# A change to a kernel

A Trainium2 kernel in Tile. Each change is traced through the code before it is run; then its result is given, and at the end why.

## The inputs

From the reference program:

~~~python
D_MODEL = 1024
BATCH = 1
SEQ = 512
DEPTH = 2
GLA_HEADS = 4
GLA_DK = 64
GLA_DV = 128
GLA_RANK = 16
GLA_TAU = 16.0
GLA_CHUNK = 64
DIFF_HEADS = 4
DIFF_DH = 64
DIFF_DV = 2 * DIFF_DH
Q_BLOCK = 128
A_QK = GLA_HEADS * GLA_DK
A_V = GLA_HEADS * GLA_DV
B_QK = DIFF_HEADS * 2 * DIFF_DH
B_V = DIFF_HEADS * DIFF_DV
EVEN_IN = 2 * A_QK + 2 * A_V + GLA_RANK + 2 * B_QK + B_V
EVEN_MIX = A_V + B_V
DIL_PATTERNS = ((128, 1), (512, 4), (2048, 16))
DIL_GROUPS = 3
DIL_HEADS = 4
DIL_DH = 128
ODD_IN = DIL_GROUPS * 3 * DIL_HEADS * DIL_DH
ODD_MIX = DIL_HEADS * DIL_DH
D_FF = 2816
CONV_W = 3
EPS = 1e-6
N_EVEN = (DEPTH + 1) // 2
N_ODD = DEPTH // 2
kernel_name = "hybrid_gla_diffattn_dilated_convffn"
_drawn_inputs = setup_inputs
def setup_inputs(seed: int = 0) -> dict:
    key = jax.random.key(seed)
    ks = iter(jax.random.split(key, 32))
    nrm = lambda shape, scale: jax.random.normal(next(ks), shape, jnp.float32) * scale
    gain = lambda shape: 1.0 + nrm(shape, 0.02)
    return {
        "x": nrm((BATCH, SEQ, D_MODEL), 1.0),
        "norm_mix": gain((DEPTH, D_MODEL)),
        "norm_ffn": gain((DEPTH, D_MODEL)),
        "ev_w_in": nrm((N_EVEN, D_MODEL, EVEN_IN), D_MODEL ** -0.5),
        "ev_w_a2": nrm((N_EVEN, GLA_RANK, A_QK), GLA_RANK ** -0.5),
        "ev_b_a": nrm((N_EVEN, A_QK), 0.1),
        "ev_gla_gain": gain((N_EVEN, GLA_DV)),
        "ev_dq_gain": gain((N_EVEN, DIFF_DH)),
        "ev_dk_gain": gain((N_EVEN, DIFF_DH)),
        "ev_lq1": nrm((N_EVEN, DIFF_DH), 0.1),
        "ev_lk1": nrm((N_EVEN, DIFF_DH), 0.1),
        "ev_lq2": nrm((N_EVEN, DIFF_DH), 0.1),
        "ev_lk2": nrm((N_EVEN, DIFF_DH), 0.1),
        "ev_diff_gain": gain((N_EVEN, DIFF_DV)),
        "ev_w_out": nrm((N_EVEN, EVEN_MIX, D_MODEL), EVEN_MIX ** -0.5),
        "od_w_in": nrm((N_ODD, D_MODEL, ODD_IN), D_MODEL ** -0.5),
        "od_q_gain": gain((N_ODD, DIL_DH)),
        "od_k_gain": gain((N_ODD, DIL_DH)),
        "od_w_out": nrm((N_ODD, ODD_MIX, D_MODEL), ODD_MIX ** -0.5),
        "ffn_w_up": nrm((DEPTH, D_MODEL, 2 * D_FF), D_MODEL ** -0.5),
        "ffn_conv_w": nrm((DEPTH, CONV_W, 1, 2 * D_FF), CONV_W ** -0.5),
        "ffn_conv_b": nrm((DEPTH, 2 * D_FF), 0.01),
        "ffn_w_down": nrm((DEPTH, D_FF, D_MODEL), D_FF ** -0.5),
    }
def setup_inputs(seed=0):
    import zlib
    import numpy as np
    out = dict(_drawn_inputs(seed))
    spreads = {}
    factors = {'norm_ffn': 3.058,
     'ev_b_a': 3.018,
     'ev_gla_gain': 6.433,
     'ev_dq_gain': 4.656,
     'ev_dk_gain': 5.064,
     'ev_lq1': 6.298,
     'ev_lk1': 8.0,
     'ev_diff_gain': 4.884,
     'od_q_gain': 8.0,
     'od_k_gain': 8.0,
     'ffn_conv_b': 6.316,
     'ev_lq2': 8.0,
     'ev_lk2': 8.0}
    for name, (base, spread) in spreads.items():
        noise = np.random.default_rng([zlib.crc32(name.encode()), seed]).standard_normal(out[name].shape)
        drawn = base * np.exp(spread * noise) if base else spread * noise
        out[name] = __import__('jax').numpy.asarray(drawn.astype(out[name].dtype))
    for name, factor in factors.items():
        out[name] = (out[name] * factor).astype(out[name].dtype)
    return out
~~~

## The kernel

This version passes the check below.

~~~python
import heapq
from contextlib import ExitStack
import numpy as np
import concourse.bass as bass
import concourse.tile as tile
from concourse import mybir
from concourse._compat import with_exitstack
F32 = mybir.dt.float32
F32R = mybir.dt.float32r
I32 = mybir.dt.int32
AF = mybir.ActivationFunctionType
ALU = mybir.AluOpType
AX = mybir.AxisListType
PSUM = bass.MemoryType.PSUM
P = 128
S = 512
D = 1024
DC = D // P
NT = S // P
DFF = 2816
NF = DFF // P
EPS = 1e-6
NEG = -1e30
C_ID, C_LT, C_SM = 0, P, 2 * P
C_KEEP = C_SM + 8
C_E0, C_E1, C_B, C_SU, C_W0, C_W1, C_W2, C_MC, C_MB, C_MC2, C_MD = (C_KEEP + i * P for i in range(11))
C_N = C_MD + P
def constants():
    i = np.arange(P)
    col, row = i[None, :], i[:, None]
    same = (row // 64) == (col // 64)
    c = np.zeros((P, C_N), np.float32)
    c[:, C_ID:C_ID + P] = np.eye(P)
    c[:, C_E0:C_E0 + P] = np.where((col < 64) & (row <= col), -1 / 16, 0)
    c[:, C_E1:C_E1 + P] = np.where(col < 64, np.where((row > col) & (row < 64), 1 / 16, 0),
                                   np.where((row >= 64) & (row <= col), -1 / 16, 0))
    c[:, C_B:C_B + P] = np.where(same & (row <= col), 1 / 16, 0)
    c[:, C_SU:C_SU + P] = np.where(row > col, 1 / 16, 0)
    c[:, C_MC:C_MC + P] = np.where(col > row, NEG, 0)
    trow, tcol = (4 * (v % 32) + v // 32 for v in (row, col))
    c[:, C_MC2:C_MC2 + P] = np.where(tcol > trow, NEG, 0)
    c[:, C_MB:C_MB + P] = np.where(tcol < trow, NEG, 0)
    c[:, C_MD:C_MD + P] = np.where((row % 4 == col % 4) & (col <= row), 0, NEG)
    c[:, C_LT:C_LT + P] = np.where(row <= col, 1, 0)
    c[:, C_SM + 0] = 1 / 16
    c[:, C_SM + 1] = np.where(i < 64, 1 / 16, 0)
    c[:, C_SM + 2] = np.where(i < 64, 1, 0)
    c[:, C_SM + 3] = np.where(i < 64, 0.125, 0)
    c[:, C_SM + 4] = np.where(i < 64, 0, 0.125)
    c[:, C_SM + 5] = 1.0
    c[:, C_SM + 6] = EPS
    return c
GROUPS = ((0, 8), (8, 8), (16, 6))
LEAD = 2
HOME = 64
def weight_slabs():
    slabs = []
    def tok(w, c0, n):
        nk = 2 if n == 512 else 4
        slabs.extend((w, 0, k * P, nk, c0, n) for k in range(0, DC, nk))
    def ffn(i):
        for gi, (f0, n) in enumerate(GROUPS):
            for j in range(f0 + (gi > 0), f0 + n + (gi < 2)):
                slabs.extend(("ffn_w_up", i, 0, DC, half + j * P, P) for half in (0, DFF))
            slabs.extend(("ffn_w_down", i, f0 * P, n, c * P, P) for c in range(DC))
    for c0, n in ((2576, 512), (1552, 512), (2064, 512), (0, 512), (1280, 272), (512, 512), (1024, 256)):
        tok("ev_w_in", c0, n)
    for r0 in (512, 0):
        slabs.extend(("ev_w_out", 0, r0, 4, c0, 256) for c0 in range(0, D, 256))
    ffn(0)
    for g, kind in ((0, 0), (0, 1), (1, 0), (1, 1), (2, 0), (2, 1), (0, 2), (1, 2), (2, 2)):
        tok("od_w_in", g * 1536 + kind * 512, 512)
    slabs.extend(("od_w_out", 0, 0, 4, c0, 256) for c0 in range(0, D, 256))
    ffn(1)
    return slabs
def lay_out(a):
    def cols(v):
        return np.moveaxis(v.reshape(*v.shape[:-1], -1, P), -1, 0).reshape(P, -1)
    two = [np.tile(a[k], 2) for k in ("ev_dq_gain", "ev_dk_gain")]
    one = [a[k] for k in ("ev_gla_gain", "ev_diff_gain", "od_q_gain", "od_k_gain")]
    conv = np.concatenate([a["ffn_conv_w"][:, :, 0], a["ffn_conv_b"][:, None]], axis=1)
    weights = [a[w][i, r0:r0 + nk * P, c0:c0 + n].reshape(nk, P, n).transpose(1, 0, 2).ravel()
               for w, i, r0, nk, c0, n in weight_slabs()]
    return {
        "xT": a["x"][0].T.reshape(DC, P, S),
        "weights": np.concatenate(weights),
        "prm": np.concatenate([cols(v) for v in [a["norm_mix"], a["norm_ffn"]] + one + two] + [cols(conv)], axis=1),
        "lqk": np.stack([a[k] for k in ("ev_lq1", "ev_lk1", "ev_lq2", "ev_lk2")]).reshape(1, 4, 64),
        "wa2": np.concatenate([a["ev_w_a2"][0], a["ev_b_a"].reshape(1, -1)]),
        "consts": constants(),
    }
@with_exitstack
def trunk_kernel(ctx: ExitStack, tc: tile.TileContext, x, weights, params, lqks, w_a2, consts, out):
    nc = tc.nc
    V, A, G, T = nc.vector, nc.scalar, nc.gpsimd, nc.tensor
    per = ctx.enter_context(tc.tile_pool(name="per", bufs=1))
    wp = ctx.enter_context(tc.tile_pool(name="wp", bufs=2))
    sm = ctx.enter_context(tc.tile_pool(name="sm", bufs=4))
    tmp = ctx.enter_context(tc.tile_pool(name="tmp", bufs=2))
    ps = ctx.enter_context(tc.tile_pool(name="ps", bufs=8, space=PSUM))
    dr = ctx.enter_context(tc.tile_pool(name="dr", bufs=1, space=bass.MemoryType.DRAM))
    ctx.enter_context(tc.manual_schedule(engines={T.engine}))
    def bank():
        return ps.tile([P, 512], F32, name="bank")
    LN_EXP = "natural_log_exp_and_others"
    A.preload_act_table_set(LN_EXP)
    cst = per.tile([P, HOME * 5], F32, name="cst")[:, :C_KEEP]
    ident = cst[:, C_ID:C_ID + P]
    ones = cst[:, C_SM + 5:C_SM + 6]
    def con(c0, n=P):
        return cst[:, c0:c0 + n]
    SLAB = 1088
    slabs = []
    off = 0
    for _, _, _, a, _, b in weight_slabs():
        slabs.append((weights[off:off + P * a * b].rearrange("(p n) -> p n", p=P), a, b))
        off += P * a * b
    loaded = []
    def load_next():
        src, a, b = slabs[len(loaded)]
        n = a * b
        raw = wp.tile([P, SLAB], F32, name="raw", bufs=3)
        hi = wp.tile([P, SLAB], F32R, name="hi", bufs=3)
        lo = wp.tile([P, SLAB], F32R, name="lo", bufs=3)
        cut = n if loaded else n // 2
        for c0 in range(0, n, cut):
            c1 = min(n, c0 + cut)
            nc.sync.dma_start(raw[:, c0:c1], src[:, c0:c1])
            r = A.activation(hi[:, c0:c1], raw[:, c0:c1], AF.Copy)
            if not loaded:
                tc.keep_in_program_order(r)
            V.tensor_tensor(out=lo[:, c0:c1], in0=raw[:, c0:c1], in1=hi.bitcast(F32)[:, c0:c1], op=ALU.subtract)
        v = [t[:, :n].rearrange("p (a b) -> p a b", a=a) for t in (hi, lo)]
        loaded.append(v)
    used = [0]
    def slab():
        i = used[0]
        used[0] += 1
        while len(loaded) < min(i + 3, len(slabs)):
            load_next()
        return loaded[i]
    xT = per.tile([P, DC, S], F32, name="xT")
    hhi = per.tile([P, DC, S], F32R, name="hhi")
    hlo = per.tile([P, DC, S], F32R, name="hlo")
    def split(hi, lo, src, gain):
        if gain is None:
            A.activation(hi, src, AF.Copy)
            V.tensor_tensor(out=lo, in0=src, in1=hi.bitcast(F32), op=ALU.subtract)
        else:
            A.activation(hi, src, AF.Copy, scale=gain)
            V.scalar_tensor_tensor(out=lo, in0=src, scalar=gain, in1=hi.bitcast(F32), op0=ALU.mult, op1=ALU.subtract)
    def rsqrt(dst, ss, scale, work=None):
        shape = list(dst.shape)
        a, y, u = work or (sm.tile(shape, F32, name=f"rs_{x}{shape[1]}") for x in "ayu")
        V.tensor_scalar(a, ss, scale, EPS, ALU.mult, ALU.add)
        A.activation(y, a, AF.Ln)
        A.activation(y, y, AF.Exp, scale=-0.5)
        V.tensor_tensor(out=u, in0=y, in1=y, op=ALU.mult)
        V.scalar_tensor_tensor(out=u, in0=u, scalar=-0.5, in1=a, op0=ALU.mult, op1=ALU.mult)
        V.scalar_tensor_tensor(out=dst, in0=u, scalar=1.5, in1=y, op0=ALU.add, op1=ALU.mult)
    def to_h(c, gain):
        split(hhi[:, c], hlo[:, c], xT[:, c], gain[:, c:c + 1])
    sqacc = [None]
    def sumsq(c, first):
        if first:
            sqacc[0] = per.tile([P, S], F32, name="sqacc", tag="row", bufs=1)
            tc.keep_in_program_order(A.activation(sqacc[0], xT[:, c], AF.Square))
        else:
            sq = tmp.tile([P, S], F32, name="sq")
            A.activation(sq, xT[:, c], AF.Square)
            V.tensor_tensor(out=sqacc[0], in0=sqacc[0], in1=sq, op=ALU.add)
    class Rstd:
        def __init__(self):
            self.r, self.pb, self.i = None, None, 0
        def add(self, views):
            if self.i == 0:
                self.pb = bank()
            for v in views:
                T.matmul(self.pb[:, self.i:self.i + 1], v, ones, start=(self.i == 0), stop=(self.i == NT - 1))
                self.i += 1
            if self.i == NT:
                self.r = per.tile([P, NT], F32, name="rstd4", bufs=2)
                rsqrt(self.r, self.pb[:, :NT], 1.0 / D)
    def rstd_rows():
        pb = bank()
        T.matmul(pb, ones.to_broadcast([P, P]), sqacc[0], start=True, stop=True)
        bc = per.tile([P, S], F32, name="rstd_bc", tag="row", bufs=1)
        a, y, u = (tmp.tile([P, S], F32, name="qn", bufs=3) for _ in range(3))
        rsqrt(bc, pb, 1.0 / D, (a, y, u))
        return bc
    prm = per.tile([P, 38], F32, name="prm")
    gmix = [prm[:, 8 * i:8 * i + 8] for i in range(2)]
    gffn = [prm[:, 16 + 8 * i:24 + 8 * i] for i in range(2)]
    g_gla = prm[:, 32:33]
    g_diff = prm[:, 33:34]
    g_odd = prm[:, 34:35]
    g_dqk = prm[:, 36:37]
    conv = per.tile([P, 2, 4, 2 * NF], F32, name="conv")
    lam = per.tile([P, 40], F32, name="lam")[:, 0:1]
    def masked(out, sc, mask, nm):
        V.tensor_tensor_reduce(out=out, in0=sc, in1=mask, scale=-1.0, scalar=3e38, op0=ALU.add, op1=ALU.min,
                               accum_out=nm)
    now = [0.0]
    events = []
    count = [0]
    def at(delay, fn, tag):
        count[0] += 1
        heapq.heappush(events, (now[0] + delay, count[0], tag, fn))
    def fire():
        while events and events[0][0] <= now[0]:
            heapq.heappop(events)[3]()
    def pe(us):
        now[0] += us
    def run(steps):
        for us in steps:
            pe(us)
            fire()
    def drain(tag):
        while any(e[2] == tag for e in events):
            e = heapq.heappop(events)
            now[0] = max(now[0], e[0])
            e[3]()
    PASS = 0.216 / 512
    def tok_gemm(n, lhs, evict, before=None):
        ps = [bank() for _ in range(NT)]
        nsl = 4 if n == 512 else 2
        kper = DC // nsl
        for s in range(nsl):
            whi, wlo = slab()
            if before is not None:
                before(s)
            for t in range(NT):
                for k in range(kper):
                    kc = s * kper + k
                    for j, (a, b) in enumerate(((hhi, whi), (hlo, whi), (hhi, wlo))):
                        T.matmul(ps[t][:, :n], lhs(a[:, kc], t), b[:, k, :n],
                                 start=(kc == 0 and j == 0), stop=(kc == DC - 1 and j == 2))
                if s == nsl - 1:
                    evict(t, ps[t])
                yield 3 * kper * n * PASS
    def nat(v, t):
        return v[:, t * P:(t + 1) * P]
    def feat_gemm(nk, ncol, rhi, rlo, evict):
        whi, wlo = slab()
        for d in range(ncol // P):
            ps = bank()
            for k in range(nk):
                for j, (w, r) in enumerate(((whi, rhi), (wlo, rhi), (whi, rlo))):
                    T.matmul(ps, w[:, k, d * P:(d + 1) * P], r(k), start=(k == 0 and j == 0),
                             stop=(k == nk - 1 and j == 2))
            evict(d, ps)
            yield 3 * nk * 512 * PASS
    def add_x(d, ps):
        V.tensor_tensor(out=xT[:, d], in0=xT[:, d], in1=ps, op=ALU.add)
    def heads(v, n=4):
        return v.rearrange("p (h d) -> p h d", h=n)
    def norm_scale(src, nh, r=None):
        sq = tmp.tile([P, S], F32, name="sq")
        if r is None:
            V.tensor_tensor(out=sq, in0=src, in1=src, op=ALU.mult)
        else:
            A.activation(sq, src, AF.Square, scale=r)
        ss = sm.tile([P, nh], F32, name=f"ss{nh}")
        V.tensor_reduce(out=ss, in_=heads(sq, nh), axis=AX.X, op=ALU.add)
        rr = sm.tile([P, nh], F32, name=f"rr{nh}")
        rsqrt(rr, ss, nh / 512)
        if r is not None:
            V.tensor_scalar(rr, rr, r, None, ALU.mult)
        return rr
    def transposes(src):
        pt = bank()
        for h in range(4):
            T.transpose(pt[:, h * P:(h + 1) * P], src[:, h * P:(h + 1) * P], ident)
        pe(0.43)
        return heads(pt)
    def qk_evict(dst, gain, nh, r, tag, then=None, put=None):
        def f(t, ps):
            rr = norm_scale(ps, nh, r(t))
            qn = tmp.tile([P, S], F32, name="qn", bufs=3)
            V.tensor_tensor(out=heads(qn, nh), in0=heads(ps, nh),
                            in1=rr.unsqueeze(2).to_broadcast([P, nh, 512 // nh]), op=ALU.mult)
            def tr():
                pt = transposes(qn)
                to = dst[:, :, t * P:(t + 1) * P]
                if put is not None:
                    to, pt = put(dst, t), pt.rearrange("p h (t l) -> p h t l", t=NT)
                if gain is None:
                    A.activation(to, pt, AF.Copy)
                else:
                    A.activation(to, pt, AF.Copy, scale=gain)
                if then is not None:
                    then(t)
            at(6.5 + t, tr, tag)
        return f
    def scaled(dst, r, c0=0, n=512, then=None):
        def f(t, ps):
            A.activation(dst[:, t, c0:c0 + n], ps[:, :n], AF.Copy, scale=r(t))
            if then is not None:
                then(t)
        return f
    rs4 = Rstd()
    def r0(t):
        return rs4.r[:, t:t + 1]
    with tc.tile_pool(name="m0", bufs=1) as m0, tc.tile_pool(name="t0", bufs=2) as t0:
        def t8(name, dt=F32):
            return m0.tile([P, 4, 512], dt, name=name, tag="t8", bufs=8)
        def t2(shape, name):
            return t0.tile(shape, F32, name=name, tag="t2", bufs=9)
        wide = m0.tile([P, 4 * P], F32, name="wide")
        tri = m0.tile([P, 4, P], F32R, name="tri")
        lqk, tr4 = t2([P, 4, 64], "lqk"), t2([P, 4, P], "tr4")
        def load_params():
            L = nc.sync
            L.dma_start(cst, consts[:, :C_KEEP])
            L.dma_start(tr4, consts[:, C_E0:C_W0].rearrange("p (a b) -> p a b", a=4))
            L.dma_start(wide, consts[:, C_W0:C_MC + P])
            L.dma_start(lqk, lqks.to_broadcast([P, 4, 64]))
            L.dma_start(conv.rearrange("p i q c -> p (i q c)"), params[:, 38:])
        def prepare_params():
            V.tensor_scalar(prm[:, 34:35], prm[:, 34:35], prm[:, 35:36], float(P) ** -0.5, ALU.mult, ALU.mult)
            V.tensor_scalar(prm[:, 36:37], prm[:, 36:37], prm[:, 37:38], 0.125, ALU.mult, ALU.mult)
            V.tensor_scalar(prm[:, 33:34], prm[:, 33:34], 1.0 - (0.8 - 0.6), None, ALU.mult)
            V.tensor_copy(tri, tr4)
            lp = t2([P, 2, 64], "lp")
            le = t2([P, 2], "le")
            lv = lqk.rearrange("p (m q) d -> p m q d", q=2)
            V.tensor_tensor(out=lp, in0=lv[:, :, 0], in1=lv[:, :, 1], op=ALU.mult)
            V.tensor_reduce(out=le, in_=lp, axis=AX.X, op=ALU.add)
            A.activation(le, le, AF.Exp)
            V.tensor_scalar(lam, le[:, 0:1], le[:, 1:2], 0.8 - 0.6, ALU.subtract, ALU.add)
        nc.sync.dma_start(prm, params[:, :38])
        for i in range(4):
            for c in (2 * i, 2 * i + 1):
                nc.sync.dma_start(xT[:, c], x[c])
                if i == 0:
                    to_h(c, gmix[0])
                    if c == 0:
                        load_next()
            if i in (1, 2):
                load_next()
        def before(s):
            if s < 3:
                for c in (2 * s + 2, 2 * s + 3):
                    to_h(c, gmix[0])
            for c in range(max(0, 2 * s - 2), 2 * s if s < 3 else DC):
                sumsq(c, c == 0)
            if s == 2:
                load_params()
                at(6.0, prepare_params, "params")
            if s == 3:
                at(2.0, lambda: rs4.add([nat(sqacc[0], t) for t in range(NT)]), "params")
        bv, qT, kT, aqk, ag, ohi, olo, av = (t8("bv"), t8("qT"), t8("kT"), t8("aqk"), t8("ag"), t8("ohi", F32R),
                                             t8("olo", F32R), t8("av"))
        wa2 = m0.tile([32, 256], F32, name="wa2")
        V.memset(wa2, 0.0)
        G.dma_start(wa2[0:17], w_a2)
        ar = m0.tile([P, NT, 32], F32, name="ar")
        V.memset(ar, 0.0)
        V.memset(ar[:, :, 16:17], 1.0)
        def head_norm(src, n, dst_hi, dst_lo, gain, gate, tag):
            rr = norm_scale(src, 4)
            if gate is not None:
                V.tensor_tensor(out=src, in0=src, in1=gate, op=ALU.mult)
            on = tmp.tile([P, S], F32, name="qn", bufs=3)
            V.tensor_tensor(out=heads(on), in0=heads(src), in1=rr.unsqueeze(2).to_broadcast([P, 4, P]), op=ALU.mult)
            def tr():
                split(dst_hi[:, :, n * P:(n + 1) * P], dst_lo[:, :, n * P:(n + 1) * P], transposes(on), gain)
            at(7.5, tr, tag)
        FILL = 1.2
        SLOPE = 0.55
        DTR = 5.5
        DPV = 2.5
        def diff_scores(i):
            n, h = divmod(i, 4)
            nk = (n + 1) * P
            pr, zs = [], []
            for m in range(2):
                sc = bank()
                rs = slice(64 * m, 64 * m + 64)
                T.matmul(sc[:, :nk], qT[rs, h, n * P:(n + 1) * P], kT[rs, h, :nk], start=True, stop=True)
                pe(4 * nk * PASS)
                nm = sm.tile([P, 16], F32, name="nm")[:, 0:1]
                p = t2([P, 512], f"p{m}")
                masked(p[:, :nk], sc[:, :nk], wide[:, 4 * P - nk:], nm)
                z = sm.tile([P, 1], F32, name=f"z{m}")
                A.activation(p[:, :nk], p[:, :nk], AF.Exp, bias=nm, scale=-1.0, accum_out=z)
                V.reciprocal(z, z)
                pr.append(p)
                zs.append(z)
            V.tensor_scalar(zs[1], zs[1], lam, None, ALU.mult)
            V.tensor_scalar(pr[1][:, :nk], pr[1][:, :nk], zs[1], None, ALU.mult)
            V.scalar_tensor_tensor(out=pr[0][:, :nk], in0=pr[0][:, :nk], scalar=zs[0], in1=pr[1][:, :nk],
                                   op0=ALU.mult, op1=ALU.subtract)
            at(DTR, lambda: diff_tr(n, h, pr[0]), "diff")
            if i < 15:
                at(FILL + SLOPE * (n + 1), lambda: diff_scores(i + 1), "diff")
        def diff_tr(n, h, w):
            nk = (n + 1) * P
            pt = bank()
            for j in range(n + 1):
                T.transpose(pt[:, j * P:(j + 1) * P], w[:, j * P:(j + 1) * P], ident)
            pe(0.107 * (n + 1))
            wT = t2([P, 512], "wT")
            A.activation(wT[:, :nk], pt[:, :nk], AF.Copy)
            at(DPV, lambda: diff_pv(n, h, wT), "diff")
        po = {}
        def diff_pv(n, h, wT):
            if h == 0:
                po[n] = bank()
            for j in range(n + 1):
                T.matmul(po[n][:, h * P:(h + 1) * P], wT[:, j * P:(j + 1) * P], bv[:, j, h * P:(h + 1) * P],
                         start=(h == 0 and j == 0), stop=(h == 3 and j == n))
            pe(0.218 * (n + 1))
            if h == 3:
                o = t0.tile([P, 512], F32, name="o")
                A.activation(o, po[n], AF.Copy)
                head_norm(o, n, ohi, olo, g_diff, None, "diff")
                if n == NT - 1:
                    at(0.5, lambda: gla_sums(0), "gla")
        def after_k(t):
            if t == NT - 1:
                at(1.0, lambda: diff_scores(0), "diff")
        la = m0.tile([P, NT, 2, 256], F32R, name="la")
        dd = m0.tile([P, NT, 8], F32, name="dd")
        St = m0.tile([P, 4, P], F32, name="St")
        Ss = m0.tile([P, 4, P], F32, name="Ss")
        scl = m0.tile([P, 4], F32, name="scl")
        V.memset(scl, 1.0)
        ltm = con(C_LT).bitcast(I32)[:, None, :].to_broadcast([P, 4, P])
        def agr_evict(t, ps):
            A.activation(ar[:, t, 0:16], ps[:, 256:272], AF.Copy, scale=r0(t))
            scaled(ag, r0, 256, 256)(t, ps)
            at(1.0, lambda: decay1(t), "gla")
        def decay1(t):
            pt = bank()
            T.transpose(pt[:32, :P], ar[:, t], ident)
            pe(0.1)
            arT = t0.tile([32, P], F32, name="arT", bufs=1)
            V.tensor_copy(arT, pt[:32, :P])
            at(2.0, lambda: decay2(t, arT), "gla")
        def decay2(t, arT):
            py = bank()
            T.matmul(py[:, :256], arT, wa2, start=True, stop=True)
            pe(0.43)
            ye = t2([P, 2, 256], "ye")
            y, e = ye[:, 0], ye[:, 1]
            A.activation(y, py[:, :256], AF.Copy)
            V.scalar_tensor_tensor(out=e, in0=y, scalar=-1.0, in1=y, op0=ALU.mult, op1=ALU.min)
            A.activation(e, e, AF.Exp)
            A.activation(e, e, AF.Ln, bias=1.0)
            y2 = t2([P, 4, 2, 64], "y2")
            for u in range(2):
                V.scalar_tensor_tensor(out=y2[:, :, u], in0=heads(y), scalar=0.0, in1=heads(e), op0=ALU.min,
                                       op1=ALU.subtract)
            split(heads(la[:, t, 0]), heads(la[:, t, 1]), y2[:, :, 0], None)
            at(4.0, lambda: decay3(t, y2), "gla")
        def decay3(t, y2):
            pd = bank()
            for h in range(4):
                T.matmul(pd[:, 2 * h:2 * h + 2], y2[:, h], con(C_SM, 2), start=(h == 0), stop=(h == 3))
            pe(0.3)
            A.activation(dd[:, t], pd[:, :8], AF.Exp)
        GTICK = 6.0
        def gla_sums(n):
            pe_, pb = bank(), bank()
            for b, q0 in ((pe_, 0), (pb, 2)):
                for u in range(2):
                    for m in range(2):
                        T.matmul(b[:, u * 256:u * 256 + 256], tri[:, q0 + u], la[:, n, m], start=(u == 0 and m == 0),
                                 stop=(u == 1 and m == 1))
            pe(0.87)
            ee = t2([P, 2, 4, 64], "ee")
            eb = t2([P, 2, 4, 64], "eb")
            A.activation(ee.rearrange("p a h d -> p (a h d)"), pe_, AF.Exp)
            A.activation(eb.rearrange("p a h d -> p (a h d)"), pb, AF.Exp)
            q = heads(aqk[:, n, 0:256])
            k = heads(aqk[:, n, 256:512])
            ks = t2([P, 4, 2, 64], "ks")
            qs = t2([P, 4, 2, 64], "qs")
            V.scalar_tensor_tensor(out=ks[:, :, 0], in0=ee[:, 0], scalar=con(C_SM + 2, 1), in1=k, op0=ALU.mult,
                                   op1=ALU.mult)
            V.tensor_tensor(out=ks[:, :, 1], in0=ee[:, 1], in1=k, op=ALU.mult)
            for u in range(2):
                V.scalar_tensor_tensor(out=qs[:, :, u], in0=eb[:, 0], scalar=con(C_SM + 3 + u, 1), in1=q,
                                       op0=ALU.mult, op1=ALU.mult)
            kd = None
            if n < NT - 1:
                kd = t2([P, 4, 2, 64], "kd")
                for u in range(2):
                    V.tensor_tensor(out=kd[:, :, u], in0=eb[:, 1], in1=k, op=ALU.mult)
            at(5.0, lambda: gla_tr(n, ks, qs, kd), "gla")
            if n < NT - 1:
                at(GTICK, lambda: gla_sums(n + 1), "gla")
        def gla_tr(n, ks, qs, kd):
            ksT = t2([P, 4, P], "ksT")
            qsT = t2([P, 4, P], "qsT")
            A.activation(ksT, transposes(ks.rearrange("p h a d -> p (h a d)")), AF.Copy)
            V.tensor_copy(qsT, transposes(qs.rearrange("p h a d -> p (h a d)")))
            at(3.0, lambda: gla_att(n, ksT, qsT, kd), "gla")
        def gla_att(n, ksT, qsT, kd):
            pa = bank()
            for h in range(4):
                T.matmul(pa[:, h * P:(h + 1) * P], ksT[:, h], qsT[:, h], start=(h == 0), stop=(h == 3))
            pe(0.87)
            att = t2([P, 4, P], "att")
            G.memset(att, 0.0)
            V.copy_predicated(out=att, mask=ltm, data=heads(pa))
            when_landed(lambda: gla_out(n, att, qsT, kd))
        landed = []
        waiting = []
        def when_landed(fn):
            if len(landed) == 2:
                at(3.0, fn, "gla")
            else:
                waiting.append(fn)
        def landing(t):
            if t == NT - 1:
                landed.append(1)
                if len(landed) == 2:
                    for i, fn in enumerate(waiting):
                        at(1.0 + 3 * i, fn, "gla")
        def gla_out(n, att, qsT, kd):
            po = bank()
            for h in range(4):
                hs = slice(h * P, (h + 1) * P)
                T.matmul(po[:, hs], att[:, h], av[:, n, hs], start=(h == 0), stop=(h == 3 and n == 0))
                if n > 0:
                    T.matmul(po[:, hs], qsT[:, h], Ss[:, h], start=False, stop=(h == 3))
            pe(0.87 if n == 0 else 1.75)
            o = t0.tile([P, 512], F32, name="o")
            A.activation(o, po, AF.Copy)
            if n < NT - 1:
                V.tensor_copy(scl[64:128, :], dd[64:128, n + 1].rearrange("p (h u) -> p h u", u=2)[:, :, 1])
                pv = bank()
                for h in range(4):
                    hs = slice(h * P, (h + 1) * P)
                    T.matmul(pv[:, hs], kd[:, h], av[:, n, hs], start=(h == 0), stop=(h == 3))
                pe(1.6)
                pvv = heads(pv)
                if n == 0:
                    V.tensor_copy(St, pvv)
                else:
                    for h in range(4):
                        V.scalar_tensor_tensor(out=St[:, h], in0=St[:, h], scalar=dd[:, n, 2 * h:2 * h + 1],
                                               in1=pvv[:, h], op0=ALU.mult, op1=ALU.add)
                for h in range(4):
                    V.tensor_scalar(Ss[:, h], St[:, h], scl[:, h:h + 1], None, ALU.mult)
            head_norm(o, n, oahi, oalo, g_gla, ag[:, n], "gla")
        def agr1_evict(t, ps):
            scaled(ag, r0, 0, 256)(t, ps)
            if t == NT - 1:
                A.activation(ag.rearrange("p t d -> p (t d)"), ag.rearrange("p t d -> p (t d)"), AF.Silu)
                tc.keep_in_program_order(A.preload_act_table_set(LN_EXP))
            landing(t)
        def late(t, ps):
            at(8.0, lambda: scaled(bv, r0)(t, ps), "params")
        run(tok_gemm(512, nat, late, before))
        run(tok_gemm(512, nat, qk_evict(qT, g_dqk, 8, r0, "diff")))
        run(tok_gemm(512, nat, qk_evict(kT, None, 8, r0, "diff", after_k)))
        run(tok_gemm(512, nat, scaled(aqk, r0)))
        run(tok_gemm(272, nat, agr_evict))
        oahi, oalo = t8("oahi", F32R), t8("oalo", F32R)
        run(tok_gemm(512, nat, scaled(av, r0, then=landing)))
        run(tok_gemm(256, nat, agr1_evict))
        for half, (hi, lo) in enumerate(((ohi, olo), (oahi, oalo))):
            drain(("diff", "gla")[half])
            for c0 in range(0, DC, 2):
                def ev(d, ps, c0=c0, half=half):
                    add_x(c0 + d, ps)
                    if half == 1:
                        to_h(c0 + d, gffn[0])
                        sumsq(c0 + d, c0 + d == 0)
                run(feat_gemm(4, 256, lambda k: hi[:, k], lambda k: lo[:, k], ev))
    def ffn(i, done):
        with tc.tile_pool(name=f"f{i}", bufs=2) as fp:
            def up(j):
                whi, wlo = slab()
                ps = bank()
                for kc in range(DC):
                    for m, (w, r) in enumerate(((whi, hhi), (wlo, hhi), (whi, hlo))):
                        T.matmul(ps, w[:, kc], r[:, kc], start=(kc == 0 and m == 0),
                                 stop=(kc == DC - 1 and m == 2))
                pe(3 * DC * 512 * PASS)
                return ps
            def conv3(ps, j, name):
                u = fp.tile([P, S], F32, name="u" + name)
                c = fp.tile([P, S], F32, name="c" + name)
                V.tensor_tensor(out=u, in0=ps, in1=bc, op=ALU.mult)
                cw = [conv[:, i, q, j:j + 1] for q in range(4)]
                A.activation(c, u, AF.Identity, bias=cw[3], scale=cw[2])
                V.scalar_tensor_tensor(out=c[:, 1:], in0=u[:, :S - 1], scalar=cw[1], in1=c[:, 1:], op0=ALU.mult,
                                       op1=ALU.add)
                V.scalar_tensor_tensor(out=c[:, 2:], in0=u[:, :S - 2], scalar=cw[0], in1=c[:, 2:], op0=ALU.mult,
                                       op1=ALU.add)
                return c
            ghi, glo = {}, {}
            def gate(j, pg, pv):
                cg = conv3(pg, j, "g")
                cv = conv3(pv, NF + j, "v")
                silu = A.activation(cg, cg, AF.Silu)
                if j == NF - 1:
                    tc.keep_in_program_order(A.preload_act_table_set(LN_EXP))
                V.tensor_tensor(out=cv, in0=cg, in1=cv, op=ALU.mult)
                ghi[j] = fp.tile([P, S], F32R, name="ghi", bufs=10)
                glo[j] = fp.tile([P, S], F32R, name="glo", bufs=10)
                split(ghi[j], glo[j], cv, None)
            def chunk(j):
                pg = up(j)
                gate(j, pg, up(NF + j))
                fire()
            def down(gi):
                f0, n = GROUPS[gi]
                last = gi == len(GROUPS) - 1
                def part(c, w, ps, ks, ts=slice(0, S)):
                    for k in ks:
                        for m, (a, b) in enumerate(((w[0], ghi), (w[1], ghi), (w[0], glo))):
                            T.matmul(ps[:, ts], a[:, k], b[f0 + k][:, ts], start=(k == 0 and m == 0),
                                     stop=(k == n - 1 and m == 2))
                    pe(3 * len(ks) * (ts.stop - ts.start) * PASS)
                def end(c, ps, ts=slice(0, S)):
                    V.tensor_tensor(out=xT[:, c, ts], in0=xT[:, c, ts], in1=ps[:, ts], op=ALU.add)
                    if last:
                        done(c, ts)
                first = min(LEAD, DC) if last else 0
                pend = []
                for c in range(first):
                    w, ps = slab(), bank()
                    part(c, w, ps, range(n - 1))
                    pend.append((c, w, ps))
                for c, w, ps in pend:
                    part(c, w, ps, (n - 1,))
                    end(c, ps)
                for c in range(first, DC):
                    w = slab()
                    parts = 2 if last and i == 1 and c == DC - 1 else 1
                    for q in range(parts):
                        ps, ts = bank(), slice(q * S // parts, (q + 1) * S // parts)
                        part(c, w, ps, range(n), ts)
                        fire()
                        end(c, ps, ts)
            p0 = up(0), up(NF)
            bc = rstd_rows()
            p1 = up(1), up(NF + 1)
            gate(0, *p0)
            gate(1, *p1)
            for gi, (f0, n) in enumerate(GROUPS):
                for j in range(f0 + (1 if gi else 2), f0 + n + (gi < 2)):
                    chunk(j)
                down(gi)
    def by_res(v):
        return v.rearrange("p (l r) -> p r l", r=4)
    def done0(c, ts):
        hi, lo = (v[:, c].rearrange("p (r l) -> p r l", r=4) for v in (hhi, hlo))
        split(hi, lo, by_res(xT[:, c]), gmix[1][:, c:c + 1])
        sumsq(c, c == 0)
    ffn(0, done0)
    rs1s = Rstd()
    def make_rs(s):
        if s in (1, 2):
            rs1s.add([by_res(sqacc[0])[:, t] for t in (2 * s - 2, 2 * s - 1)])
    def rs1(t):
        return rs1s.r[:, t:t + 1]
    with tc.tile_pool(name="m1", bufs=1) as m1:
        def t8(name, dt=F32):
            return m1.tile([P, 4, 512], dt, name=name, tag="t8", bufs=4)
        st0 = m1.tile([P, HOME], F32, name="st0")[:, :8 * NT].rearrange("p (t a h) -> p t a h", t=NT, a=2)
        st12 = m1.tile([P, NT, 2, 2, 4], F32, name="st12")
        st = [st0, st12[:, :, 0], st12[:, :, 1]]
        masks = m1.tile([P, 4, P], F32, name="masks")
        nc.sync.dma_start(masks, consts[:, C_MC:].rearrange("p (a b) -> p a b", a=4))
        PR = [m1.tile([P, 4, 7, P], F32, name="PR0")] + [m1.tile([P, 4, NT, P], F32, name=f"PR{g}") for g in (1, 2)]
        vts = [m1.tile([P, NT, 512], F32, name=f"vt{g}") for g in range(3)]
        fac = []
        weighed = set()
        def probs(dst, sc, g, t, h):
            nk = sc.shape[1]
            m = masks[:, 3 - nk // P:3].rearrange("p a b -> p (a b)") if g == 0 else masks[:, 3 * (g - 1)]
            nm = st[g][:, t, 0, h:h + 1]
            masked(dst, sc, m, nm)
            A.activation(dst, dst, AF.Exp, bias=nm, scale=-1.0, accum_out=st[g][:, t, 1, h:h + 1])
        def scores(g, t, q, k):
            ts = slice(t * P, (t + 1) * P)
            if g == 0:
                nk = P if t == 0 else 2 * P
                for hp in range(2):
                    sc = bank()
                    for h in range(2):
                        o = h * 256
                        T.matmul(sc[:, o:o + nk], q[:, 2 * hp + h, ts], k[:, 2 * hp + h, (t + 1) * P - nk:(t + 1) * P],
                                 start=(h == 0), stop=(h == 1))
                    pe(8 * nk * PASS)
                    for h in range(2):
                        b0 = max(0, 2 * t - 1)
                        dst = PR[0][:, 2 * hp + h, b0:b0 + nk // P].rearrange("p b k -> p (b k)")
                        probs(dst, sc[:, h * 256:h * 256 + nk], 0, t, 2 * hp + h)
            else:
                sc = bank()
                for h in range(4):
                    hs = slice(h * P, (h + 1) * P)
                    T.matmul(sc[:, hs], q[:, h, ts], k[:, h, ts], start=(h == 0), stop=(h == 3))
                pe(0.87)
                for h in range(4):
                    probs(PR[g][:, h, t], sc[:, h * P:(h + 1) * P], g, t, h)
            if t < NT - 1:
                at(5.0, lambda: scores(g, t + 1, q, k), "scores")
            elif g == 0:
                residues()
            elif g == 2:
                factors()
        s0 = m1.tile([P, HOME], F32, name="s0")[:, :8 * NT].rearrange("p (t a h) -> p t a h", t=NT, a=2)
        f0 = m1.tile([P, HOME], F32, name="f0")[:, :NT * 4].rearrange("p (t h) -> p t h", t=NT)
        d0 = dr.tile([P, NT, 8], F32, name="d0")
        e0 = dr.tile([P, NT, 4], F32, name="e0")
        def residues():
            G.dma_start(d0, st0.rearrange("p t a h -> p t (a h)"))
            for t in range(NT):
                G.dma_start(s0[32 * t:32 * t + 32].rearrange("p r a h -> p r (a h)"),
                            d0.rearrange("(r l) t c -> t l r c", r=4)[t])
        def factors():
            sn = [s0, st[1], st[2]]
            mx = m1.tile([P, NT, 4], F32, name="mx")
            V.tensor_tensor(out=mx, in0=sn[0][:, :, 0], in1=sn[1][:, :, 0], op=ALU.min)
            V.tensor_tensor(out=mx, in0=mx, in1=sn[2][:, :, 0], op=ALU.min)
            eg = m1.tile([P, 3, NT, 4], F32, name="eg")
            for g in range(3):
                V.tensor_tensor(out=eg[:, g], in0=mx, in1=sn[g][:, :, 0], op=ALU.subtract)
            A.activation(eg.rearrange("p g t h -> p (g t h)"), eg.rearrange("p g t h -> p (g t h)"), AF.Exp)
            den = m1.tile([P, NT, 4], F32, name="den")
            dt = m1.tile([P, NT, 4], F32, name="dt")
            V.tensor_tensor(out=den, in0=eg[:, 0], in1=sn[0][:, :, 1], op=ALU.mult)
            for g in (1, 2):
                V.tensor_tensor(out=dt, in0=eg[:, g], in1=sn[g][:, :, 1], op=ALU.mult)
                V.tensor_tensor(out=den, in0=den, in1=dt, op=ALU.add)
            V.reciprocal(den, den)
            for g in range(3):
                V.tensor_tensor(out=eg[:, g], in0=eg[:, g], in1=den, op=ALU.mult)
            G.dma_start(e0, eg[:, 0])
            for r in range(4):
                G.dma_start(f0[32 * r:32 * r + 32], e0.rearrange("(t l) r h -> r l t h", t=NT)[r])
            fac.extend((f0, eg[:, 1], eg[:, 2]))
            for i in range(12):
                at(10.0 + 3.5 * i, lambda i=i: weigh(i // 4, i % 4), "weigh")
        def weigh(g, h):
            nb = 7 if g == 0 else 4
            for b in range(nb):
                t = (b + 1) // 2 if g == 0 else b
                V.tensor_scalar(PR[g][:, h, b], PR[g][:, h, b], fac[g][:, t, h:h + 1], None, ALU.mult)
            def tr():
                for b0 in range(0, nb, 4):
                    n = min(4, nb - b0)
                    pt = bank()
                    for b in range(n):
                        T.transpose(pt[:, b * P:(b + 1) * P], PR[g][:, h, b0 + b], ident)
                    pe(0.107 * n)
                    A.activation(PR[g][:, h, b0:b0 + n].rearrange("p b k -> p (b k)"), pt[:, :n * P], AF.Copy)
                weighed.add((g, h))
            at(1.5, tr, "weigh")
        def pv(groups, h):
            po = bank()
            blocks = [(g, b) for g in groups for b in range(7 if g == 0 else 4)]
            for i, (g, b) in enumerate(blocks):
                t, kb = ((b + 1) // 2, b // 2) if g == 0 else (b, b)
                T.matmul(po[:, t * P:(t + 1) * P], vts[g][:, kb, h * P:(h + 1) * P], PR[g][:, h, b], start=(i == 0),
                         stop=(i == len(blocks) - 1))
            pe(0.218 * len(blocks))
            return po
        def pv0(h):
            if (0, h) not in weighed:
                at(2.0, lambda: pv0(h), "pv")
                return
            po = pv((0,), h)
            A.activation(oacc[:, h].rearrange("p (r t l) -> p t r l", r=4, t=NT),
                         po.rearrange("p (t r l) -> p t r l", t=NT, r=4), AF.Copy)
        def after_k(g, q, k):
            def f(t):
                if t == NT - 1:
                    at(2.5 if g == 0 else 1.0, lambda: scores(g, 0, q, k), "scores")
            return f
        def by_tile(dst, r):
            return dst.rearrange("p h (t r l) -> p r h t l", t=NT, r=4)[:, r]
        def values0(r, ps):
            vs = m1.tile([P, 512], F32, name="vs", bufs=2)
            A.activation(vs, ps, AF.Copy, scale=rs1(r))
            for t in range(NT):
                G.dma_start(vts[0][32 * r:32 * r + 32, t], vs[32 * t:32 * t + 32])
        for g in range(3):
            q, k = t8("q"), t8("k")
            put = by_tile if g == 0 else None
            run(tok_gemm(512, nat, qk_evict(q, g_odd, 4, rs1, "scores", put=put), make_rs if g == 0 else None))
            run(tok_gemm(512, nat, qk_evict(k, None, 4, rs1, "scores", after_k(g, q, k), put)))
        oacc = m1.tile([P, 4, S], F32, name="oacc")
        for g in range(3):
            if g == 2:
                drain("scores")
                for h in range(4):
                    at(3.0 + 4 * h, lambda h=h: pv0(h), "pv")
            run(tok_gemm(512, nat, values0 if g == 0 else scaled(vts[g], rs1)))
        drain("weigh")
        drain("pv")
        o1hi, o1lo = t8("o1hi", F32R), t8("o1lo", F32R)
        for h in range(4):
            po = pv((1, 2), h)
            V.tensor_tensor(out=oacc[:, h], in0=oacc[:, h], in1=po, op=ALU.add)
            hi, lo = (v[:, h].rearrange("p (l r) -> p l r", r=4) for v in (o1hi, o1lo))
            split(hi, lo, oacc[:, h].rearrange("p (r l) -> p l r", r=4), None)
        for c0 in range(0, DC, 2):
            def ev1(d, ps, c0=c0):
                add_x(c0 + d, ps)
                to_h(c0 + d, gffn[1])
                sumsq(c0 + d, c0 + d == 0)
            run(feat_gemm(4, 256, lambda k: o1hi[:, k], lambda k: o1lo[:, k], ev1))
    def done1(c, ts):
        A.dma_start(out[c, :, ts], xT[:, c, ts])
    ffn(1, done1)
def kernel(**inputs):
    import concourse.bacc as _bacc
    from concourse.bass_utils import run_bass_kernel_spmd as _run
    nc = _bacc.Bacc("TRN2", target_bir_lowering=False, num_devices=1)
    arrays, args = {}, []
    for name, a in lay_out(inputs).items():
        a = np.ascontiguousarray(a)
        arrays[f"in_{name}_dram"] = a
        args.append(nc.dram_tensor(f"in_{name}_dram", a.shape, mybir.dt.from_np(a.dtype), kind="ExternalInput").ap())
    args.append(nc.dram_tensor("out_0_dram", (DC, P, S), F32, kind="ExternalOutput").ap())
    with tile.TileContext(nc) as tc:
        trunk_kernel(tc, *args)
    r = _run(nc, [arrays], core_ids=[0])
    yT = r.results[0]["out_0_dram"].reshape(D, S)
    return np.ascontiguousarray(yT.T)[None]
~~~

## The check

Each version is built for the chip and then run in the instruction-level simulator with its race detector on. The run must end, and the outputs must be finite and agree with the reference within bounds. A version can fail by a data race, a semaphore race, a deadlock, NaN or inf, wrong values, a read of memory that it has not written, or a refusal by the build. The simulator fills memory that was never written with NaN and refuses most reads of bytes that still belong to an earlier tile. Tile gives a tile its slot at its first write; tiles of one tag take their slots in the order in which the code first writes them, while other ready work may be reordered; a deadlock over slots is found when the kernel is built.

## Change 1, to the kernel above

~~~diff
--- before.py
+++ after.py
@@ -351,9 +351,10 @@
                 at(2.0, lambda: rs4.add([nat(sqacc[0], t) for t in range(NT)]), "params")
         bv, qT, kT, aqk, ag, ohi, olo, av = (t8("bv"), t8("qT"), t8("kT"), t8("aqk"), t8("ag"), t8("ohi", F32R),
                                              t8("olo", F32R), t8("av"))
-        wa2 = m0.tile([32, 256], F32, name="wa2")
+        wa2 = m0.tile([P, 256], F32, name="wa2")
         V.memset(wa2, 0.0)
-        G.dma_start(wa2[0:17], w_a2)
+        for t in range(NT):
+            G.dma_start(wa2[32 * t:32 * t + 17], w_a2)
         ar = m0.tile([P, NT, 32], F32, name="ar")
         V.memset(ar, 0.0)
         V.memset(ar[:, :, 16:17], 1.0)
@@ -430,21 +431,28 @@
         def agr_evict(t, ps):
             A.activation(ar[:, t, 0:16], ps[:, 256:272], AF.Copy, scale=r0(t))
             scaled(ag, r0, 256, 256)(t, ps)
-            at(1.0, lambda: decay1(t), "gla")
-        def decay1(t):
+            if t == NT - 1:
+                at(1.5, decay1, "gla")
+        def decay1():
             pt = bank()
-            T.transpose(pt[:32, :P], ar[:, t], ident)
+            T.transpose(pt[:, :P], ar.rearrange("p t c -> p (t c)"), ident)
             pe(0.1)
-            arT = t0.tile([32, P], F32, name="arT", bufs=1)
-            V.tensor_copy(arT, pt[:32, :P])
-            at(2.0, lambda: decay2(t, arT), "gla")
-        def decay2(t, arT):
-            py = bank()
-            T.matmul(py[:, :256], arT, wa2, start=True, stop=True)
-            pe(0.43)
+            arT = t0.tile([P, P], F32, name="arT", bufs=1)
+            V.tensor_copy(arT, pt[:, :P])
+            at(2.5, lambda: decay2(arT, 0), "gla")
+        def decay2(arT, u):
+            for t in (2 * u, 2 * u + 1):
+                rs = slice(32 * t, 32 * t + 32)
+                py = bank()
+                T.matmul(py[:, :256], arT[rs], wa2[rs], start=True, stop=True)
+                at(3.0 * (t % 2), lambda t=t, py=py: decay_y(t, py[:, :256]), "gla")
+            pe(0.6)
+            if u == 0:
+                at(6.0, lambda: decay2(arT, 1), "gla")
+        def decay_y(t, py):
             ye = t2([P, 2, 256], "ye")
             y, e = ye[:, 0], ye[:, 1]
-            A.activation(y, py[:, :256], AF.Copy)
+            A.activation(y, py, AF.Copy)
             V.scalar_tensor_tensor(out=e, in0=y, scalar=-1.0, in1=y, op0=ALU.mult, op1=ALU.min)
             A.activation(e, e, AF.Exp)
             A.activation(e, e, AF.Ln, bias=1.0)
@@ -453,7 +461,7 @@
                 V.scalar_tensor_tensor(out=y2[:, :, u], in0=heads(y), scalar=0.0, in1=heads(e), op0=ALU.min,
                                        op1=ALU.subtract)
             split(heads(la[:, t, 0]), heads(la[:, t, 1]), y2[:, :, 0], None)
-            at(4.0, lambda: decay3(t, y2), "gla")
+            at(6.0, lambda: decay3(t, y2), "gla")
         def decay3(t, y2):
             pd = bank()
             for h in range(4):
~~~

### Trace

1. The hunks, in order.
- Hunk 1: `wa2` grows from [32, 256] to [128, 256] in pool `m0`. It keeps one memset and gets four GpSimd DMAs of `w_a2` to partitions 32t..32t+16.
- Hunk 2a: `agr_evict` schedules `decay1` once, at t = 3. `decay1` transposes all of `ar` into one bank, and `arT` becomes [128, 128] in `t0`.
- Hunk 2b: `decay2(arT, u)` issues two matmuls on partition slices `rs`, each into its own `bank()`. The tail moves to `decay_y`, delayed 0 or 3.0. This touches PSUM tag `bank` (8 slots), tag `t2` (9 slots) and `la`.
- Hunk 3: the delay of `decay3` goes from 4.0 to 6.0; it touches `y2` and `dd`.

2. `wa2`. The memset covers all 128 partitions. The DMAs write 0..16, 32..48, 64..80 and 96..112, disjoint and in bounds, after the memset on the same tile. Bytes per partition stay 1024 for `wa2` and 512 for `arT`, so space does not grow.

3. The transpose. `ar` is [128, 4, 32]; flattened, column 32t+c holds tile t, entry c. After the transpose, `arT` partition 32t+c holds that entry for 128 tokens. Entries 0..15 come from `agr_evict`, 16 from `V.memset(ar[:, :, 16:17], 1.0)`, 17..31 from the zero memset. `decay1` runs after the t = 3 evict, so all four writes precede it.

4. The matmuls. For t = 0..3, `arT[rs]` and `wa2[rs]` both start at partition 0, 32, 64, 96, with K = 32 and a [128, 256] output at partition 0. The Trainium skill, "TensorE: Matmul & The Clock Gate", states that the row position follows the operands' start partition at 0/32/64/96. The "PSUM — Partial Sum Buffer" page warns against different row tiles writing one bank at once; `py = bank()` sits inside the loop, so each row tile has its own live tile. The product equals the old one.

5. Data dependencies come from the order of tracing, so a reader traced before its writer reads unwritten bytes. The readers are `gla_sums(n)` for `la[:, n]`, and `gla_out(n)` for `dd[64:128, n + 1]` and `dd[:, n]`. The question is whether the later decay chain still precedes them on the `now` clock.

6. GEMM clock. A 512-wide step is 3·2·0.216 = 1.296, and 16 steps give 20.7. The 272-wide GEMM has 8 steps of 3·4·272·PASS = 1.377, total 11.0. The 256-wide one has 8 steps of 1.296, total 10.4. Events add their own `pe`.

7. Start of the diff chain. Let K be the end of the `kT` GEMM. The t = 3 evict falls at K − 1.3, its `tr` at 9.5 later, about K + 8.2 or one step after. `diff_scores(0)` follows at about K + 10 to K + 11.5.

8. Length of the chain. Each link is `pe` of 8·nk·PASS = 0.43(n+1), plus delay 1.2 + 0.55(n+1), plus rounding up to the next `fire`. Bare links are 2.18, 3.16, 4.14, 5.12. From score 0 to score 15: 4·2.18 + 4·3.16 + 4·4.14 + 3·5.12 = 53.3, plus up to about 1.3 rounding per link. Score 15 lands between K + 63 and K + 83. Its own 1.7, `DTR` 5.5, `DPV` 2.5, the `pe` terms and 0.5 add about 11.5, so `gla_sums(0)` comes no earlier than K + 75.

9. Time of the last `agr_evict`, called E. The bare GEMM time is 20.7 + 11.0 − 1.4 = 30.3. Event `pe` before E: `kT` transposes 1.7, and about ten diff links (scores 1.7 + 3.5 + 2.6, transposes and PV about 1.3 + 2.6 + 1), about 14. So E is near K + 45, at most about K + 50.

10. The decay chain, with rounding. `decay1` at E + 1.5..3. `decay2(0)` at about E + 5..6. `decay_y(0)` fires in the same `fire` loop, `decay_y(1)` at about E + 9. `decay2(1)` is scheduled 0.6 + 6.0 later, about E + 13; `decay_y(2)` at once, `decay_y(3)` about E + 17. `decay3` falls at about E + 13, 16, 20, 24. With E = K + 50, all of `la` is traced by K + 67 and `dd[:, 3]` by K + 74. `gla_sums(0)` at K + 75 or later finds `la[:, 0]` written, `gla_sums(3)` comes 18 later still, and `gla_out(0)` needs more than 11 after `gla_sums(0)`. Every reader follows its writer. `drain("diff")` pops events in time order whatever their tag, so the order holds there too.

11. PSUM slots. TensorE is under `manual_schedule`, so a ninth live bank whose release needs a later TensorE instruction would deadlock. All decay events after `decay1` fall in the `av` GEMM (20.7 plus event time after E), which holds 4 banks until its last slab. `po[n]` holds one across four heads, and `po[2]` and `po[3]` do not overlap, since `diff_pv(3, 0)` follows `diff_pv(2, 3)`. That makes 5 held by later TensorE work. The two `py` make 7. `py(0)` is read by the copy traced at once; `py(1)` by a ScalarE copy traced 3.0 later.

12. Can a stall form with `py(1)` held? `diff_scores` takes two banks in turn, each freed by `masked` on VectorE. With one or two free slots they recycle, provided `masked` gets its `p` slot from `t2`. The late copy of `py(1)` depends only on its matmul and a `ye` slot in tag order. One bank always remains recyclable: 4 + 1 + 1 = 6 of 8. The `agr` banks are freed by ScalarE copies traced at their evict. At the next GEMM, four new banks enter while the `av` banks drain through `scaled`; by then both `py` pairs are traced as read, since E + 17 precedes the end of `av`.

13. `t2` slots, 9. Long holders are `pr[0]` for 5.5, `wT` for 2.5 and `y2` for 6.0. Diff links here are 4.1 to 6 apart, so at most two older `pr[0]`, one new pair `p0`/`p1` and one or two `wT` are live: about 5, 6 at worst. `y2` tiles start at about E + 6, 9, 13, 17 and live 6 to 7.5, so two are live, three briefly. `ye` is freed by instructions traced within `decay_y`. Counting tiles whose readers are traced later: two `pr[0]`, two `wT`, three `y2` give 7, and the pair in hand gives 9 for `p0`, `p1` or for `ye`, `y2` with two older `y2` counted lower. The worst case just fits. `gla_sums`, the heavy user of `t2`, starts after the last `y2` is released or at its edge.

14. Neighbours and removed waits. `arT` with `bufs=1` is now allocated once, so its slot waits vanish along with the reuse. The new VectorE copy has a single PSUM input. ScalarE's Exp and Ln are traced before the Silu of `agr1_evict`, which comes about 30 after E.

15. Weighing. Layout, values and trace order hold, and slot counts fit with a thin margin on `t2`. The riskiest new access is the matmul on `arT[96:128]` and `wa2[96:128]`. Both operands share one start that the skill lists as legal, and `py = bank()` inside the loop gives it a bank of its own. Residual risks are a refusal at that row tile, then a slot deadlock. The forecast is a pass.

Verdict before the run: it passes the check (chance of passing: 70 in 100).

### Result

The version passed the check. It also gave the right result on a Trainium2 chip.

## Why change 1 passed

A near version failed with a data race:

~~~text
PsumBankConflict: PSUM bank conflict (core 0): PE WRITE(bank_1333) and the earlier PE WRITE(bank_1333) both use PSUM bank 0, partitions 0-31, and nothing orders them: the earlier instruction is PE instruction #581 and engine PE is only synchronized with PE instructions through #563. PSUM collision: two Tensor Engine matmuls from different row tiles (stationary operands at SBUF partitions 0 and 32, tiling mode 32x128) write the same PSUM bank quadrant (partitions 0-127 and 0-127) without ordering. The PE array runs different row tiles of one tiling mode concurrently; on trn2 this is NRT error 1004 (PSUM_COLLISION) at 4 or more fp32 columns per matmul and silently wrong sums at 1-2 columns.
[cut]
~~~

From that version to this one:

~~~diff
--- before.py
+++ after.py
@@ -440,14 +440,14 @@
             arT = t0.tile([P, P], F32, name="arT", bufs=1)
             V.tensor_copy(arT, pt[:, :P])
-            at(2.5, lambda: decay2(arT), "gla")
-        def decay2(arT):
-            py = [bank() for _ in range(2)]
-            for t in (0, 2, 1, 3):
+            at(2.5, lambda: decay2(arT, 0), "gla")
+        def decay2(arT, u):
+            for t in (2 * u, 2 * u + 1):
                 rs = slice(32 * t, 32 * t + 32)
-                T.matmul(py[t // 2][:, t % 2 * 256:t % 2 * 256 + 256], arT[rs], wa2[rs], start=(t % 2 == 0),
-                         stop=(t % 2 == 1))
+                py = bank()
+                T.matmul(py[:, :256], arT[rs], wa2[rs], start=True, stop=True)
+                at(3.0 * (t % 2), lambda t=t, py=py: decay_y(t, py[:, :256]), "gla")
             pe(0.6)
-            for t in range(NT):
-                at(3.0 * t, lambda t=t: decay_y(t, py[t // 2][:, t % 2 * 256:t % 2 * 256 + 256]), "gla")
+            if u == 0:
+                at(6.0, lambda: decay2(arT, 1), "gla")
         def decay_y(t, py):
             ye = t2([P, 2, 256], "ye")
~~~

The most fragile place is the new `decay2`. `arT[rs]` and `wa2[rs]` start at partitions 0, 32, 64 and 96 with K = 32, so the four matmuls come from four row tiles, and all write PSUM from partition 0. The rule is in the Trainium skill, "PSUM — Partial Sum Buffer": different row tiles must not access one bank at the same time, and such writes into one bank × quadrant raise error 1004 at 4 or more fp32 columns per matmul. The message states the same rule.

`py = bank()` inside the `for t` loop keeps it right: each row tile writes `py[:, :256]` of its own tile, and both tiles of a pair are live together.

The near version took `py = [bank() for _ in range(2)]` and wrote `py[t // 2][:, t % 2 * 256:t % 2 * 256 + 256]`. So t = 0 and t = 1, with stationary operands at partitions 0 and 32, shared `py[0]`, which matches the partitions in the message. Disjoint columns and the order `(0, 2, 1, 3)` gave queue order only, and at 256 columns the chip would raise 1004 (not run).

`diff_scores` uses row tiles 0 and 64 and is protected the same way, by `sc = bank()` inside its `m` loop. The chip run also shows that the tile at partition 96 works.

The trace in hindsight. The deciding step was 4: it named the row-tile hazard and closed it with `py = bank()` inside the loop; step 15 repeated that line.

No step's conclusion is shown false. One figure in step 14 is too low: "about 30 after E" is the bare GEMM time, 1.4 + 20.7 + 10.4 − 1.3 = 31.2, and the `pe` of the remaining diff and decay events puts the Silu later still, which only widens the margin.

Steps 7 to 13 rested on estimates of the `now` clock, not on an exact replay. Step 10 left eight time units on paper between the last write of `la` (K + 67) and `gla_sums(0)` (K + 75); `dd[:, 3]` (K + 74) is not read by `gla_sums` and is first read in `gla_out(2)`, much later. Step 13 reached its count of 9 loosely. The result settles these: no unwritten read of `la` or `dd`, no slot deadlock on `bank` or `t2`, and no refusal of the matmul on `arT[96:128]`.

To carry over. When a change slices matmul operands at different 32-partition starts, check that each row tile writes a PSUM tile of its own; disjoint columns of one bank and issue order on TensorE do not keep the writes apart.
